# A change to a kernel

A Trainium2 kernel in raw Bass. Each change is traced through the code before it is run; then its result is given, and at the end why.

## The inputs

From the reference program:

~~~python
D_MODEL = 1024
BATCH = 1
SEQ = 512
DEPTH = 1
DEC_BATCH = 1
DEC_SEQ = 32
PAST_LEN = 256
CHUNK = 64
Q_BLOCK = 128
HEAD_DIM = 64
N_HEADS_A = 8
N_HEADS_B = 8
WIDTH_A = N_HEADS_A * HEAD_DIM
WIDTH_B = N_HEADS_B * HEAD_DIM
IDX_HEADS = 8
IDX_DIM = 64
TOPK_MAX = 256
ROPE_THETA = 500000.0
EPS = 1e-6
NEG_INF = -1e30
D_IN = 4 * WIDTH_A + IDX_HEADS * IDX_DIM + IDX_DIM + IDX_HEADS + 4 * WIDTH_B + 2 * D_MODEL
kernel_name = "dsa_stickbreaking_gated_hybrid_step"
_drawn_inputs = setup_inputs
def setup_inputs(seed: int = 0) -> dict:
    key = jax.random.key(seed)
    ks = jax.random.split(key, 16)
    nrm = lambda k, shape, scale: jax.random.normal(k, shape, jnp.float32) * scale
    return {
        "x_prompt": nrm(ks[0], (BATCH, SEQ, D_MODEL), 1.0),
        "x_sample": nrm(ks[1], (DEC_BATCH, DEC_SEQ, D_MODEL), 1.0),
        "cache_a_k": nrm(ks[2], (DEPTH, DEC_BATCH, PAST_LEN, N_HEADS_A, HEAD_DIM), 1.0),
        "cache_a_v": nrm(ks[3], (DEPTH, DEC_BATCH, PAST_LEN, N_HEADS_A, HEAD_DIM), 1.0),
        "cache_idx_k": nrm(ks[4], (DEPTH, DEC_BATCH, PAST_LEN, IDX_DIM), 1.0),
        "cache_b_k": nrm(ks[5], (DEPTH, DEC_BATCH, PAST_LEN, N_HEADS_B, HEAD_DIM), 1.0),
        "cache_b_v": nrm(ks[6], (DEPTH, DEC_BATCH, PAST_LEN, N_HEADS_B, HEAD_DIM), 1.0),
        "norm_g": 1.0 + nrm(ks[7], (DEPTH, D_MODEL), 0.02),
        "w_in": nrm(ks[8], (DEPTH, D_MODEL, D_IN), D_MODEL ** -0.5),
        "q_norm_g": 1.0 + nrm(ks[9], (DEPTH, HEAD_DIM), 0.02),
        "k_norm_g": 1.0 + nrm(ks[10], (DEPTH, HEAD_DIM), 0.02),
        "idx_k_norm_g": 1.0 + nrm(ks[11], (DEPTH, IDX_DIM), 0.02),
        "w_a_out": nrm(ks[12], (DEPTH, WIDTH_A, D_MODEL), WIDTH_A ** -0.5),
        "w_b_out": nrm(ks[13], (DEPTH, WIDTH_B, D_MODEL), WIDTH_B ** -0.5),
        "w_o": nrm(ks[14], (DEPTH, D_MODEL, D_MODEL), D_MODEL ** -0.5),
    }
def setup_inputs(seed=0):
    import zlib
    import numpy as np
    out = dict(_drawn_inputs(seed))
    spreads = {}
    factors = {'cache_b_k': 3.033, 'norm_g': 2.844, 'q_norm_g': 8.0, 'idx_k_norm_g': 2.759}
    for name, (base, spread) in spreads.items():
        noise = np.random.default_rng([zlib.crc32(name.encode()), seed]).standard_normal(out[name].shape)
        drawn = base * np.exp(spread * noise) if base else spread * noise
        out[name] = __import__('jax').numpy.asarray(drawn.astype(out[name].dtype))
    for name, factor in factors.items():
        out[name] = (out[name] * factor).astype(out[name].dtype)
    return out
~~~

## The kernel

This version passes the check below. Parts that the changes do not touch are left out, as marked.

~~~python
from contextlib import ExitStack
import numpy as np
import concourse.bass as bass
from concourse import mybir
F32 = mybir.dt.float32
F32R = mybir.dt.float32r
BF16 = mybir.dt.bfloat16
ALU = mybir.AluOpType
ACT = mybir.ActivationFunctionType
AX = mybir.AxisListType
P = 128
D = 1024
KC = D // P
SEQ, DEC, PAST = 512, 32, 256
NT = SEQ + DEC
HALF_NT = NT // 2
H, HD = 8, 64
PAIRS = H // 2
W = H * HD
# ... lines 20 to 30 left out
UC = 256
# ... lines 32 to 44 left out
PACK = 1280
KIND = {"vb": "tm", "ka": "tm", "qa": "tm", "va": "tm", "kb": "fm", "qb": "fm", "ub": "fm", "ua": "fm"}
COL = {"vb": VB, "kb": KB, "qb": QB, "ka": KA, "qa": QA, "va": VA, "ua": UA, "ub": UB}
UNITS = [(n, KIND[n[:2]]) for n in ("vb0", "vb1", "ka0", "ka1", "kb0", "kb1", "qb0", "qb1", "ub0", "qa0", "qa1", "ub1",
# ... lines 49 to 54 left out
FAST = [f"gate{d}" for d in range(3, D // P)]
# ... lines 56 to 58 left out
U = {name: i for i, (name, _) in enumerate(UNITS)}
GROUPS = []
# ... lines 61 to 68 left out
def groups_of(*names):
    return [g for n in names for g in range(FIRST_GROUP[U[n]], LAST_GROUP[U[n]] + 1)]
STEPS = [(p, blocks) for p in range(PAIRS) for blocks in ((3,), (2,), (1, 0))]
N_STEPS = len(STEPS) + 1
# ... lines 73 to 76 left out
B_SLOTS = 2 * (N_STEPS + 2)
B_FILL = groups_of("qb1", "ub0", "qa0", "qa1", "ub1", "ua0", "ua1")[:B_SLOTS]
POST_B = groups_of("va0")
A_FILL = groups_of("va1", "gate0", "gate1")
U_GROUPS = groups_of("ub0", "ub1", "ua0", "ua1")
assert DOT_FILL + PRE_B + B_FILL + POST_B + A_FILL == list(range(FIRST_GROUP[U["vb1"]] + 4, len(GROUPS)))
# ... lines 83 to 86 left out
TWOS = (N_STEPS + 1) // 2
def a_fill(d):
    return A_FILL[2 * d:2 * d + 2]
def steps_of(d):
    return [t for t in (2 * d, 2 * d + 1) if 0 <= t < N_STEPS]
# ... lines 92 to 102 left out
for _g in range(len(GROUPS)):
    if _g in DOT_FILL:
        BANK.append((6, 7, 4, 5)[DOT_FILL.index(_g) % 4])
    elif _g in PRE_B:
        BANK.append((6, 7, 2, 3)[PRE_B.index(_g) % 4])
    elif _g in B_FILL:
        BANK.append((7, 2, 3)[B_FILL.index(_g) % 3])
    elif _g in POST_B:
        BANK.append((7, 6)[POST_B.index(_g) % 2])
    elif _g in A_FILL:
        _k = A_FILL.index(_g)
# ... lines 114 to 126 left out
def raw_count(u):
    return 16 * (u // 2 + 1)
# ... lines 129 to 132 left out
def sample_units(name):
    return sum(UNITS[v][1] == "tm" for v in range(U[name] + 1))
def big_index(u):
    return sum(kind != "mix" for _, kind in UNITS[:u])
ITEMS = ([("iq", p) for p in range(PAIRS)] + [("ik", 0), ("is", 0)]
# ... lines 138 to 142 left out
ITEM_BANK = [n % 6 for n in range(len(ITEMS))]
# ... lines 144 to 149 left out
OUT_BANK = [4, 5, 6, 7, 0, 1, 2, 3]
FORMS = {"b11": 0, "t1": 1, "t3": 2, "t2": 3, "t4": 4, "b22": 5, "b21": 6}
QUAD = {"b11": 0, "b12": 1, "b22": 2, "b21": 3}
PARTS = [("b11",), ("t1", "t3"), ("t2", "t4"), ("b22", "b21")]
QUARTER = KC * UC // 4
SLOT = 7 * QUARTER
# ... lines 156 to 161 stand in the diff
def build(nc, x_kw_qi, cache_a_k, cache_a_v, cache_idx_k, cache_b_k, cache_b_v, q_norm_g, k_norm_g,
          idx_k_norm_g, rope_const, w_units, w_mixes,
          y_fm, new_a_k_p, new_a_v_p, new_idx_k_p, new_b_k_fm, new_b_v_p,
          new_a_k_s, new_a_v_s, new_idx_k_s, new_b_v_s):
    with ExitStack() as ctx:
        place = [(nc.sbuf_base + 63) // 64 * 64]
        def sb_at(name, cols, dt, at):
            return nc.alloc_sbuf_tensor_at(name, [P, cols], dt, offset=at)
        def sb(name, cols, dt=F32):
            at = place[0]
            place[0] += (4 * cols + 31) // 32 * 32
            return sb_at(name, cols, dt, at)
        def sem(name):
            return ctx.enter_context(nc.semaphore(name))
        def by(c, ap):
            return ap.rearrange("p (c n) -> p c n", c=c)
        xhi = by(KC, sb("xhi", KC * NT, F32R)[:, :])
        xlo = by(KC, sb("xlo", KC * NT, F32R)[:, :])
        raw = by(2, sb("raw", 2 * KC * UC)[:, :])
# ... lines 181 to 186 left out
        q_flat = sb("q_flat", H * NT)[:, :]
        qP = by(PAIRS, q_flat[:, 0:PAIRS * NT])
        at_k = place[0]
        kT = by(PAIRS, sb("kT", PAIRS * KEYS)[:, :])
        at_tm = place[0]
# ... lines 192 to 197 left out
        wk_flat = sb("wk", 5 * PACK)[:, :]
        wk = by(5, wk_flat)
# ... lines 200 to 204 left out
        bias = sb("bias", PACK)[:, :]
# ... lines 206 to 230 left out
        stages = [by(4, sb_at(f"stage{k}", 4 * CHUNK_COLS, F32, at)[:, :]) for k, at in enumerate((at_tm, at_wk))]
        fhi = by(KC, sb_at("fhi", KC * FIRST, F32R, at_v)[:, :])
        flo = by(KC, sb_at("flo", KC * FIRST, F32R, at_v + 4 * KC * FIRST)[:, :])
        assert at_v + 8 * KC * FIRST <= at_tm and 16 * CHUNK_COLS <= 16 * PACK
# ... lines 235 to 240 left out
        iq_flat = sb_at("iq_flat", H * NT, F32R, at_q)[:, :]
# ... lines 242 to 244 left out
        ikT = by(2, sb_at("ikT", 2 * KEYS, F32R, at_k)[:, :])
        relus = by(4, wk_flat[:, 0:4 * SEQ])
        sig = wk_flat[:, 0:2048].rearrange("p (d r n) -> p d r n", d=2, r=2)
        rest = wk_flat[:, 2048:4096].rearrange("p (d r n) -> p d r n", d=2, r=2)
        aT = wk_flat[:, 4096:6144].rearrange("p (d r n) -> p d r n", d=2, r=2)
        start_z = wk_flat[:, 6144:6400].bitcast(BF16)
        later = start_z[:, 3 * P:4 * P]
        prob = wk_flat[:, 0:2048].rearrange("p (d r n) -> p d r n", d=2, r=2)
        probT = wk_flat[:, 2048:4096].rearrange("p (d r n) -> p d r n", d=2, r=2)
        v_flat = sb_at("gates_v", 7 * W, F32, at_v)[:, :]
        gates = ([by(2, wk_flat[:, c:c + 2 * NT]) for c in (4096, 4096 + 2 * NT, 0, 2 * NT, 4 * NT)]
                 + [by(2, v_flat[:, c:c + 2 * NT]) for c in (0, 2 * NT, 4 * NT)])
        ohi_a = by(PAIRS, sb_at("ohi_a", PAIRS * NT, F32R, at_tm)[:, :])
        ohi_b = by(PAIRS, sb_at("ohi_b", PAIRS * NT, F32R, at_bias)[:, :])
        olo = by(2 * PAIRS, sb_at("olo", 2 * PAIRS * NT, F32R, at_o)[:, :])
        mhi, mlo = xhi, xlo
        res = by(KC, sb_at("res", KC * NT, F32, at_q)[:, :])
        half_x = KC // 2 * HALF_NT
        s_hi, s_lo = {}, {}
# ... lines 264 to 277 stand in the diff
        assert at_q + 8 * SLOT <= at_tm and at_whi + 8 * SLOT <= at_v
        PS = ctx.enter_context(nc.psum_tensor("PS", [P, 8 * 512], F32))
        ps = by(8, PS[:, :])
        flat = PS[:, :]
        x_in = [sem(f"x_in{c}") for c in range(KC)]
        f_in, x0_in, x_hi0 = sem("f_in"), sem("x0_in"), sem("x_hi0")
        raw_ready = [sem("raw_ready0"), sem("raw_ready1")]
        const_in, cache_i_in, cache_bk_in, cache_bv_in, cache_ak_in, cache_av_in, res_in = (
            sem(n) for n in ("const_in", "cache_i_in", "cache_bk_in", "cache_bv_in", "cache_ak_in", "cache_av_in",
                             "res_in"))
        w_hi, w_lo, const_ready = (sem(n) for n in ("w_hi", "w_lo", "const_ready"))
        x_sq, x_added, x_ss, x_mean, x_rs = (sem(n) for n in ("x_sq", "x_added", "x_ss", "x_mean", "x_rs"))
        x_hi, x_lo, f_hi, f_lo, x_st = (sem(n) for n in ("x_hi", "x_lo", "f_hi", "f_lo", "x_st"))
        f_hi0, chunk_done, xs_scaled, xn_hi, xn_lo = (
            sem(n) for n in ("f_hi0", "chunk_done", "xs_scaled", "xn_hi", "xn_lo"))
        kw_done, kw_raw_out, qi_done, qi_out, qi_rows = (
            sem(n) for n in ("kw_done", "kw_raw_out", "qi_done", "qi_out", "qi_rows"))
        r_wide_ready, rb_done, rb_out = (sem(n) for n in ("r_wide_ready", "rb_done", "rb_out"))
        sample_rows, group_done, group_act, group_dve = (
            sem(n) for n in ("sample_rows", "group_done", "group_act", "group_dve"))
        kw_tr, kw_out, ki_ss, ki_rs, i_rows = (sem(n) for n in ("kw_tr", "kw_out", "ki_ss", "ki_rs", "i_rows"))
        item_done, item_hi, item_lo, item_out = (sem(n) for n in ("item_done", "item_hi", "item_lo", "item_out"))
        dot_done, relu_done, acc_done = (sem(n) for n in ("dot_done", "relu_done", "acc_done"))
        topk_step, bias_done, bias_rep = (sem(n) for n in ("topk_step", "bias_done", "bias_rep"))
        k_rows, q_rows = sem("k_rows"), sem("q_rows")
        squared, summed_up, rooted, neg_done = (sem(n) for n in ("squared", "summed_up", "rooted", "neg_done"))
        z_begun, z_done, sig_done, scan_done, a_done, at_done, at_out, pv_done, pv_out = (
            sem(n) for n in ("z_begun", "z_done", "sig_done", "scan_done", "a_done", "at_done", "at_out", "pv_done", "pv_out"))
        lg_done, mx_done, e_done, p_done, pt_done, pt_out, av_done, av_out = (
            sem(n) for n in ("lg_done", "mx_done", "e_done", "p_done", "pt_done", "pt_out", "av_done", "av_out"))
# ... lines 308 to 315 stand in the diff
        st_ki, st_kb, st_vb, st_ka, st_va, st_y = (sem(n) for n in ("st_ki", "st_kb", "st_vb", "st_ka", "st_va", "st_y"))
        act_chain, dve_chain, pool_chain = sem("act_chain"), sem("dve_chain"), sem("pool_chain")
        def wview(buf, uu):
            return by(2 * EC if UNITS[uu][1] == "mix" else KC, buf[:, uu % 2, 0:unit_cols(uu)])
        def rows_p(ap):
            ap = ap.rearrange("a b s h d -> (a b s) (h d)") if len(ap.shape) == 5 else ap.rearrange("a b s d -> (a b s) d")
# ... lines 322 to 324 left out
        def halved(h):
            return slice(HALF_NT * h, HALF_NT * (h + 1))
# ... lines 327 to 334 left out
        def group_out_wait(eng, g):
            eng.wait_ge(group_act if ON_ACT[g] else group_dve, outs_by(ON_ACT[g], g))
# ... lines 337 to 340 left out
        def _(sp):
            def load_unit(name):
                uu = U[name]
                if uu >= 2 and UNITS[uu - 2][1] == "fast":
                    sp.wait_ge(f_lo_done, len(PARTS) * (fast_index(uu - 2) + 1))
                elif uu >= 2:
                    sp.wait_ge(w_lo, direct_index(uu - 2) + 1)
                src = w_mixes[int(name[3:])] if UNITS[uu][1] == "mix" else w_units[big_index(uu)]
                sp.dma_start(raw[:, uu % 2, 0:unit_cols(uu)], src).then_inc(raw_ready[uu % 2], 16)
# ... lines 350 to 372 left out
            group_out_wait(sp, LAST_GROUP[U["vb1"]])
# ... lines 374 to 381 left out
            group_out_wait(sp, LAST_GROUP[U["kb1"]])
# ... lines 383 to 386 left out
            sp.dma_start(rows_p(new_a_k_p), tm[:, 0:4, W:2 * W]).then_inc(st_ka, 16)
            sp.dma_start(rows_s(new_a_k_s), tm[0:DEC, 4, W:2 * W]).then_inc(st_ka, 16)
            for name in ("ua0", "ua1", "va0", "va1"):
                load_unit(name)
            sp.wait_ge(z_done, N_STEPS)
# ... lines 392 to 394 left out
            sp.wait_ge(pv_done, N_STEPS)
# ... lines 396 to 398 left out
            group_out_wait(sp, LAST_GROUP[U["va1"]])
            sp.dma_start(rows_p(new_a_v_p), vals[:, 0:4, :]).then_inc(st_va, 16)
            sp.dma_start(rows_s(new_a_v_s), vals[0:DEC, 6, :]).then_inc(st_va, 16)
# ... lines 402 to 404 left out
            for name, _ in UNITS[U["gate2"]:]:
                load_unit(name)
                if name == "mix2":
                    sp.wait_ge(f_done, len(PRODUCTS) * len(FAST))
                    sp.dma_start(res, x_kw_qi.rearrange("c p n -> p c n")[:, :, 1:FIRST_AT]).then_inc(res_in, 16)
            for g in range(2 * KC):
                e, h = divmod(g, 2)
                sp.wait_ge(y_out, g + 1)
                sp.dma_start(y_fm[:, e, halved(h)], res[:, e, halved(h)]).then_inc(st_y, 16)
# ... lines 414 to 418 left out
        def _(pe):
# ... lines 420 to 482 left out
            def group(g):
                uu, part = GROUPS[g]
# ... lines 485 to 488 left out
                if bank_before(g) is not None:
                    group_out_wait(pe, bank_before(g))
# ... lines 491 to 525 left out
            def item(n):
# ... lines 527 to 539 left out
                last.then_inc(item_done, 1)
# ... lines 541 to 559 left out
            def z(t):
# ... lines 561 to 565 left out
                if t < len(STEPS) and t % 3 == 0:
                    group_out_wait(pe, FIRST_GROUP[U[f"qb{t // 6}"]] + 2 * (t // 3 % 2) + 1)
# ... lines 568 to 632 left out
            for t in range(N_STEPS + 2):
# ... lines 634 to 636 left out
                if t >= 2:
                    if t == 2:
                        group_out_wait(pe, max(g for g in range(B_FILL[0]) if BANK[g] == 6))
                        pe.wait_ge(cache_bv_in, 16)
                        pe.wait_ge(sample_rows, sample_units("vb1"))
                        group_out_wait(pe, LAST_GROUP[U["vb1"]])
# ... lines 643 to 651 left out
            pe.wait_ge(sig_done, N_STEPS)
            pe.wait_ge(at_out, N_STEPS)
            for bank in (2, 3):
                group_out_wait(pe, max(g for g in B_FILL if BANK[g] == bank))
# ... lines 656 to 664 left out
            def logits(t):
                if t == 0:
                    pe.wait_ge(item_out, len(ITEMS) - len(I_ITEMS))
                if t >= 2:
                    pe.wait_ge(mx_done, t - 1)
# ... lines 670 to 688 left out
                last.then_inc(lg_done, 1)
# ... lines 690 to 702 left out
            def weigh_a(t):
                if t == 0:
                    group_out_wait(pe, LAST_GROUP[U["va0"]])
                    group_out_wait(pe, A_FILL[1])
                if t == 2 * 3:
                    group_out_wait(pe, LAST_GROUP[U["va1"]])
# ... lines 709 to 714 left out
            for d in range(TWOS):
                fill = a_fill(d)
                for t in steps_of(d):
                    if d >= 2 and t == 2 * d:
                        group_out_wait(pe, a_fill(d - 1)[1])
                    logits(t)
                for k in range(2):
                    if d >= 1:
                        turn(2 * d - 2 + k, prob, p_done, pt_out, pt_done)
                    if k == 1 and d >= 1:
                        pe.wait_ge(mx_done, 2 * d + 1)
# ... lines 726 to 742 left out
            def fast_gate(i):
                banks = FAST_BANKS[i % 2]
                for n, form, block_, b in PRODUCTS:
                    part = [form in p for p in PARTS].index(True)
                    pe.wait_ge(f_lo_done, len(PARTS) * i + part + 1)
# ... lines 748 to 752 left out
                    elif n == "p5":
                        if i == 0:
                            pe.wait_ge(s_low, 3)
# ... lines 756 to 763 left out
                    elif n == "p7":
                        pe.wait_ge(f_act, 4 * i + 3)
                        if i == 0:
                            pe.wait_ge(s3_low, 1)
                    elif n == "p2":
                        if i >= 2:
                            pe.wait_ge(f_dve, 3 * (i - 2) + 3)
                        else:
                            pe.wait_ge(pt_out, N_STEPS)
# ... lines 773 to 786 left out
            def mix(d):
                uu = U[f"mix{d}"]
                pe.wait_ge(w_lo, direct_index(uu) + 1)
                if d == 0:
                    pe.wait_ge(f_dve, 3 * len(FAST))
                elif d == 1:
                    pe.wait_ge(f_act, 4 * len(FAST))
# ... lines 794 to 819 left out
            pe.wait_ge(w_lo, direct_index(U["out0"]) + 1)
# ... lines 821 to 826 left out
            for g in range(3, 2 * KC):
                if g % 4 == 0:
                    pe.wait_ge(w_lo, direct_index(U[f"out{g // 4}"]) + 1)
# ... lines 830 to 833 left out
        def _(act):
            chain = [0]
            def link(ins):
                chain[0] += 1
                ins.then_inc(act_chain, 1)
                act.wait_ge(act_chain, chain[0])
            def w_high(name):
                uu = U[name]
                act.wait_ge(raw_ready[uu % 2], raw_count(uu))
                if uu >= 2:
# ... lines 844 to 847 left out
                    elif kind == "fast":
                        act.wait_ge(f_done, len(PRODUCTS) * (len(FAST) - 1))
# ... lines 850 to 854 left out
                act.activation(whi[:, uu % 2, 0:n], raw[:, uu % 2, 0:n], ACT.Copy).then_inc(w_hi, 1)
# ... lines 856 to 858 left out
            for c in range(KC):
                if c == 0:
                    act.wait_ge(x0_in, 16)
                    act.activation(xhi[:, 0, halved(0)], x_of(0)[:, halved(0)], ACT.Copy, scale=gain_of(0)).then_inc(x_hi0, 1)
# ... lines 863 to 866 left out
                if c == 0:
                    act.activation(xhi[:, 0, halved(1)], x_of(0)[:, halved(1)], ACT.Copy, scale=gain_of(0)).then_inc(x_hi, 1)
                else:
                    act.activation(xhi[:, c, :], x_of(c), ACT.Copy, scale=gain_of(c)).then_inc(x_hi, 1)
# ... lines 871 to 885 left out
            def normed_high(c):
# ... lines 887 to 891 left out
                act.activation(xhi[:, c, :], x_of(c), ACT.Copy).then_inc(xn_hi, 1)
# ... lines 893 to 896 left out
            for h in range(2):
                act.wait_ge(kw_done, h + 1)
                act.activation(kw_raw[:, halved(h)], ps[0:KW, 6 + h, 0:HALF_NT], ACT.Copy).then_inc(kw_raw_out, 1)
# ... lines 900 to 911 left out
            def evacuate(g):
                uu, part = GROUPS[g]
# ... lines 914 to 940 left out
            def sigmoid_u(g):
                k = U_GROUPS.index(g)
                act.wait_ge(group_done, g + 1)
                if k >= 1:
                    group_out_wait(act, U_GROUPS[k - 1])
# ... lines 946 to 949 left out
            def filled(g):
                if ON_ACT[g]:
                    evacuate(g)
                elif UNITS[GROUPS[g][0]][0][0] == "u":
                    sigmoid_u(g)
                unit_next(g)
# ... lines 956 to 958 left out
            for n in I_ITEMS:
                kind, p = ITEMS[n]
                act.wait_ge(item_done, n + 1)
# ... lines 962 to 987 left out
            def square_tile(t, c, k, name):
                n = TILES[t][1]
                group_out_wait(act, FIRST_GROUP[U[name]] + t)
# ... lines 991 to 995 left out
            for k, g in enumerate(PRE_B):
                filled(g)
# ... lines 998 to 1035 left out
            for t in range(N_STEPS + 2):
                mine = b_fill(t)
                if t < N_STEPS:
                    sigmoids(t)
                if t + 1 < N_STEPS:
                    begin_z(t + 1)
                filled(mine[0])
                query_squares(2 * t)
                if 1 <= t <= N_STEPS:
                    turned(t - 1, aT, at_done, pv_done, at_out)
                filled(mine[1])
                query_squares(2 * t + 1)
            def item(n):
                kind, p = ITEMS[n]
                act.wait_ge(item_done, n + 1)
# ... lines 1051 to 1055 left out
                elif kind == "ak":
                    ins = act.activation(kT[:, p, 0:SEQ], bank, ACT.Copy)
                elif kind == "qs":
# ... lines 1059 to 1062 left out
            filled(POST_B[0])
            for n in K_ITEMS:
                item(n)
            filled(POST_B[1])
# ... lines 1067 to 1069 left out
            for g in POST_B[2:-1]:
                filled(g)
            evacuate(POST_B[-1])
            def exps(t):
                act.wait_ge(mx_done, t + 1)
# ... lines 1075 to 1077 left out
                for r in range(2):
                    for i in step_blocks(t):
                        o, n = (0, SKEYS) if i == "s" else (BLOCK_COL[i], n_keys(i))
                        pr = prob[:, t % 2, r, o:o + n]
                        last = act.activation(pr, pr, ACT.Exp, bias=nmx[:, k:k + 1], accum_out=esum[:, k:k + 1])
                        k += 1
# ... lines 1084 to 1090 stand in the diff
            def high_a(c):
                if c == 0:
                    act.wait_ge(f_done, len(PRODUCTS) * (len(FAST) - 1) + AT["p7"])
# ... lines 1094 to 1099 stand in the diff
            act.wait_ge(st_ka, 32)
            def filled_a(d, k):
                for g in a_fill(d)[k:k + 1]:
                    if ON_ACT[g]:
                        evacuate(g)
            for d in range(TWOS):
                now, ago = steps_of(d), steps_of(d - 1)
                if ago:
                    turned(ago[0], probT, pt_done, av_done, pt_out)
                exps(now[0])
                if d == TWOS - 1:
                    act.activation(top[:, 0, 0:2], unity, ACT.Sigmoid)
                filled_a(d, 0)
                if ago:
                    turned(ago[1], probT, pt_done, av_done, pt_out)
                filled_a(d, 1)
                if len(now) == 2:
                    exps(now[1])
                if d == 0:
                    unit_next(POST_B[-1])
# ... lines 1120 to 1127 stand in the diff
                    act.wait_ge(raw_ready[uu % 2], raw_count(uu))
                    if i >= 2:
                        act.wait_ge(f_done, len(PRODUCTS) * (i - 1))
                    elif i == 1:
# ... lines 1132 to 1137 stand in the diff
                    src = raw[:, uu % 2, QUARTER * QUAD[first]:QUARTER * QUAD[first] + n]
                else:
                    act.wait_ge(t_done, 3 * i + (1 if first == "t1" else 3))
                    src = slots_t[i % 2][:, o:o + n]
                act.activation(slots_hi[i % 2][:, o:o + n], src, ACT.Copy).then_inc(f_hi_done, 1)
            turned(N_STEPS - 1, probT, pt_done, av_done, pt_out)
            fast_high(0, 0)
            act.wait_ge(pt_done, N_STEPS)
            act.wait_ge(gates_done, gates_counted(EARLY_GATES, 0))
            act.activation(by(2, gates[EARLY_GATES][:, 0, :]), ps[:, 0:2, 0:HALF_NT], ACT.Sigmoid).then_inc(gates_sig, 1)
            for part in range(1, len(PARTS)):
# ... lines 1149 to 1155 stand in the diff
                bank = ps[:, FAST_BANKS[i % 2]["b" if product == "p5" else "a"], 0:HALF_NT]
                act.activation(gates[EARLY_GATES + 1 + i][:, f, halved(h)], bank, ACT.Copy).then_inc(f_act, 1)
            def next_high(i, part):
                if i + 1 < len(FAST):
                    fast_high(i + 1, part)
                elif part in (1, 3):
                    w_high(f"mix{part // 2}")
            for i in range(len(FAST)):
# ... lines 1164 to 1172 left out
                if i == len(FAST) - 1:
# ... lines 1174 to 1176 left out
                if i < EARLY_GATES:
                    group_out_wait(act, LAST_GROUP[U[f"gate{i}"]])
# ... lines 1179 to 1190 left out
        def _(dve):
            chain = [0]
            def link(ins):
                chain[0] += 1
                ins.then_inc(dve_chain, 1)
                dve.wait_ge(dve_chain, chain[0])
            def w_low(name):
                uu = U[name]
                dve.wait_ge(w_hi, direct_index(uu) + 1)
                n = unit_cols(uu)
                dve.tensor_tensor(wlo[:, uu % 2, 0:n], raw[:, uu % 2, 0:n], whi[:, uu % 2, 0:n].bitcast(F32),
                                  ALU.subtract).then_inc(w_lo, 1)
            def x_low(c):
# ... lines 1204 to 1208 left out
                dve.scalar_tensor_tensor(xlo[:, c, :], x_of(c), gain_of(c), xhi[:, c, :].bitcast(F32),
                                         ALU.mult, ALU.subtract).then_inc(x_lo, 1)
# ... lines 1211 to 1214 left out
                dve.tensor_tensor(flo[:, c, :], first_of(c), fhi[:, c, :].bitcast(F32), ALU.subtract).then_inc(f_lo, 1)
            def x_sums(c):
# ... lines 1217 to 1219 left out
                else:
                    dve.wait_ge(x_added, c)
                    last = dve.tensor_tensor(x_sum[:, 0:NT], x_sum[:, 0:NT], x_square[:, c % 4, :], ALU.add)
                    if c < KC - 1:
                        last.then_inc(x_added, 1)
                    else:
                        link(last)
# ... lines 1227 to 1235 left out
            dve.tensor_scalar(xss[:, 0:4], ps[:, 5, 0:8:2], 1.0 / D, EPS, ALU.mult, ALU.add)
            dve.tensor_scalar(xss[0:2 * DEC, 4:5], ps[0:2 * DEC, 5, 8:9], 1.0 / D, EPS, ALU.mult, ALU.add).then_inc(x_mean, 1)
# ... lines 1238 to 1243 left out
            for c in range(KC):
# ... lines 1245 to 1247 left out
                dve.tensor_tensor(xlo[:, c, :], x_of(c), xhi[:, c, :].bitcast(F32), ALU.subtract).then_inc(xn_lo, 1)
# ... lines 1249 to 1303 left out
            dve.tensor_tensor(ikT[:, 1, SEQ:SEQ + PAST], past_i, ikT[:, 0, SEQ:SEQ + PAST].bitcast(F32),
                              ALU.subtract).then_inc(item_lo, 1)
# ... lines 1306 to 1308 left out
            def evacuate(g):
# ... lines 1310 to 1315 left out
                else:
                    dve.wait_ge(u_sig, U_GROUPS.index(g) + 1)
                    su = suA if name[1] == "a" else suB
                    ins = dve.tensor_tensor(su[:, 2 * int(name[2]) + f, halved(h)], bank, silu_tmp, ALU.mult)
                ins.then_inc(group_dve, 1)
            def filled(g):
                if not ON_ACT[g]:
                    evacuate(g)
# ... lines 1324 to 1365 left out
            for n, (h, b) in enumerate(DOTS):
                dve.wait_ge(relu_done, n + 1)
                if b == "s":
                    for k in range(4):
# ... lines 1370 to 1373 left out
                        else:
                            if k == 0:
                                dve.wait_ge(acc_done, n)
                            ins = dve.scalar_tensor_tensor(scores(b), r, w, scores(b), ALU.mult, ALU.add)
# ... lines 1378 to 1384 left out
                else:
                    dve.wait_ge(acc_done, n)
                    dve.scalar_tensor_tensor(scores(b), r, w, scores(b), ALU.mult, ALU.add).then_inc(acc_done, 1)
                if h == H - 1:
                    dve.wait_ge(acc_done, n + 1)
                    if b == 3:
                        link(dve.memset(scores(3)[0:CHUNK, n_keys(3) - CHUNK:n_keys(3)], NEG))
# ... lines 1392 to 1398 left out
            link(dve.memset(bias[:, QOFF[0]:QOFF[0] + P], 0.0))
            link(dve.memset(bias[0:CHUNK, QOFF[0] + CHUNK:QOFF[0] + P], NEG))
            def mean_squares(t, k):
# ... lines 1402 to 1405 left out
                link(dve.tensor_reduce(nss[0:n, t, :], squares[k % 2][0:n, :].rearrange("p (h d) -> p h d", h=H), AX.X, ALU.add))
                dve.tensor_scalar(nss[0:n, t, :], nss[0:n, t, :], 1.0 / HD, EPS, ALU.mult, ALU.add).then_inc(summed_up, 1)
            def half_heads(n, t0, t1, c, half):
                return heads(n, t0, t1, c + half * W // 2, 4)
            def norm_scale(c, half):
                for n, t0, t1 in ((P, 0, 4), (DEC, 4, 5)):
                    v = half_heads(n, t0, t1, c, half)
                    root = nrs[0:n, t0:t1, 4 * half:4 * half + 4].unsqueeze(3).to_broadcast([n, t1 - t0, 4, HD])
                    last = dve.tensor_tensor(v, v, root, ALU.mult)
                link(last)
            def norm_gain(c, half, a):
                for n, t0, t1 in ((P, 0, 4), (DEC, 4, 5)):
                    v = half_heads(n, t0, t1, c, half)
                    gain = gk[0:n, a, :].unsqueeze(1).unsqueeze(1).to_broadcast([n, t1 - t0, 4, HD])
                    last = dve.tensor_tensor(v, v, gain, ALU.mult)
                link(last)
# ... lines 1422 to 1427 left out
            for k, g in enumerate(PRE_B):
# ... lines 1429 to 1433 left out
                elif k < K_SCALE + 2:
                    dve.wait_ge(rooted, 5)
                    norm_scale(W, k - K_SCALE)
                elif k < K_SCALE + 4:
# ... lines 1438 to 1448 left out
            def weighed(n, done, out, c0, su):
                dve.wait_ge(done, 3 * n + 3 if n < PAIRS else N_STEPS)
                group_out_wait(dve, U_GROUPS[(0 if c0 else 2 * PAIRS) + (2 * n + 2 if n < PAIRS else 2 * PAIRS) - 1])
                if n < PAIRS:
                    ins = dve.tensor_tensor(oT[:, c0 + n, 0:SEQ], ps[:, 6, :], su[:, n, 0:SEQ], ALU.mult)
                else:
                    ins = dve.tensor_tensor(oT[:, c0:c0 + PAIRS, SEQ:NT], by(PAIRS, ps[:, 6, 0:PAIRS * DEC]),
                                            su[:, :, SEQ:NT], ALU.mult)
                ins.then_inc(out, 1)
            def query_norms(slot):
                if slot == 0:
                    rotate_tiles(W, False)
                    dve.sem_inc(k_rows, 1)
# ... lines 1462 to 1470 left out
                if slot == Q_ROTATE + 5:
                    rotate_tiles(0, False)
                    dve.sem_inc(q_rows, 1)
            for t in range(N_STEPS + 2):
# ... lines 1475 to 1477 left out
                if t < N_STEPS:
                    scan(t)
                for k in range(2):
                    fill(mine[k])
                    if rounds_done != ROUNDS:
                        topk_half()
                        if rounds_done == ROUNDS:
# ... lines 1485 to 1492 stand in the diff
                    dve.wait_ge(pt_done, t - 1)
                if t == len(STEPS):
                    dve.wait_ge(bias_rep, 64)
                bank, k = 2 * (t % 2), 4 * (t % 2)
                for r in range(2):
                    for i in step_blocks(t):
                        if i == "s":
                            o, n, mask = 0, SKEYS, bias_r
                        else:
                            o, n, mask = BLOCK_COL[i], n_keys(i), bias[:, QOFF[i]:QOFF[i] + n_keys(i)]
                        last = dve.tensor_tensor_reduce(prob[:, t % 2, r, o:o + n], ps[:, bank + r, o:o + n], mask, 1.0, -3e38,
                                                        ALU.add, ALU.max, mx[:, k:k + 1])
                        k += 1
                link(last)
                k0 = 4 * (t % 2)
                dve.tensor_scalar(nmx[:, k0:k], mx[:, k0:k], -1.0, None, ALU.mult).then_inc(mx_done, 1)
            def normed(t):
# ... lines 1510 to 1512 left out
                link(dve.reciprocal(rsum[:, k:k + 2 * len(blocks)], esum[:, k:k + 2 * len(blocks)]))
# ... lines 1514 to 1516 left out
                        pr = prob[:, t % 2, r, o:o + n]
                        last = dve.tensor_scalar(pr, pr, rsum[:, k:k + 1], None, ALU.mult)
                        k += 1
                last.then_inc(p_done, 1)
            def o_low(c):
# ... lines 1522 to 1532 stand in the diff
                    for g in a_fill(d - 1):
                        unit_next(g)
                normed(now[0])
                for g in fill_d[0:1]:
                    filled(g)
                if len(now) == 2:
                    masked(now[1])
                if d >= 1 and ends_pair(2 * d - 2):
                    weighed((2 * d - 2) // 3, av_done, av_out, 0, suA)
                for g in fill_d[1:2]:
# ... lines 1543 to 1548 stand in the diff
                if part == 1:
                    dve.wait_ge(t_done, 3 * i + 2)
                uu, first = U[FAST[i]], PARTS[part][0]
                o, n = QUARTER * FORMS[first], QUARTER * len(PARTS[part])
                lo, hi = slots_lo[i % 2][:, o:o + n], slots_hi[i % 2][:, o:o + n].bitcast(F32)
                if first in QUAD:
                    src = raw[:, uu % 2, QUARTER * QUAD[first]:QUARTER * QUAD[first] + n]
                else:
# ... lines 1557 to 1562 stand in the diff
            dve.wait_ge(s3_high, 1)
            dve.tensor_tensor(s_lo["s3"], s3_sum, s_hi["s3"].bitcast(F32), ALU.subtract).then_inc(s3_low, 1)
            def added(i, product, copied, f, h):
                dve.wait_ge(f_act, 4 * i + copied)
                dve.wait_ge(f_done, len(PRODUCTS) * i + AT[product])
                bank = ps[:, FAST_BANKS[i % 2][{"p3": "b", "p7": "a", "p2": "c"}[product]], 0:HALF_NT]
                v = gates[EARLY_GATES + 1 + i][:, f, halved(h)]
                dve.tensor_tensor(v, v, bank, ALU.add).then_inc(f_dve, 1)
            def next_low(i, part):
                if i + 1 < len(FAST):
                    fast_low(i + 1, part)
                elif part in (1, 3):
                    w_low(f"mix{part // 2}")
            for i in range(len(FAST)):
# ... lines 1577 to 1587 left out
            for d in range(D // P):
# ... lines 1589 to 1598 left out
                dve.tensor_tensor(gates[d][:, 0, :], gates[d][:, 0, :], gates[d][:, 1, :], ALU.add).then_inc(mixed, 1)
                dve.wait_ge(m_hi, d + 1)
                dve.tensor_tensor(mlo[:, d, :], gates[d][:, 0, :], mhi[:, d, :].bitcast(F32), ALU.subtract).then_inc(m_lo, 1)
                w_low(f"mix{d + 2}" if d + 2 < D // P else f"out{d + 2 - D // P}")
            dve.wait_ge(res_in, 16)
            for g in range(2 * KC):
                e, h = divmod(g, 2)
                dve.wait_ge(y_done, g + 1)
                v = res[:, e, halved(h)]
                dve.tensor_tensor(v, v, ps[:, OUT_BANK[g % 8], 0:HALF_NT], ALU.add).then_inc(y_out, 1)
# ... lines 1609 to 1611 left out
        def _(pool):
            chain = [0]
            def link(ins):
                chain[0] += 1
                ins.then_inc(pool_chain, 1)
                pool.wait_ge(pool_chain, chain[0])
# ... lines 1618 to 1624 left out
            def inverse_root(out, sums, cols):
                link(pool.tensor_scalar(sums, sums, 1.0 / HD, EPS, ALU.mult, ALU.add))
                return pool.tensor_tensor(out, sums, halves[0:sums.shape[0], 0:cols], ALU.pow)
            for c in range(KC):
                pool.wait_ge(x_lo, c + 1)
                pool.tensor_copy(xst[:, c, 0:DEC], xhi[:, c, SEQ:NT].bitcast(F32))
                pool.tensor_copy(xst[:, c, DEC:2 * DEC], xlo[:, c, SEQ:NT].bitcast(F32)).then_inc(x_st, 1)
            pool.wait_ge(const_in, 64)
            pool.tensor_scalar(gk[:, 0, :], gk[:, 0, :], HD ** -0.5, 0.0, ALU.mult, ALU.add).then_inc(const_ready, 1)
# ... lines 1634 to 1636 left out
            pool.tensor_copy(xst[:, :, 0:DEC], xhi[:, :, SEQ:NT].bitcast(F32))
            pool.tensor_copy(xst[:, :, DEC:2 * DEC], xlo[:, :, SEQ:NT].bitcast(F32)).then_inc(x_st, 1)
# ... lines 1639 to 1641 left out
            pool.tensor_tensor(tm[0:DEC, 4, 0:W], tm[0:DEC, 4, 0:W], qi_low, ALU.add).then_inc(qi_rows, 1)
            link(pool.tensor_copy(ident_b, ident))
            pool.memset(later_s, NEG)
            pool.memset(start_z[:, 0:3 * P], 0.0)
            link(pool.memset(later, NEG))
            for p in range(PAIRS):
                v = later_s[DEC * p:DEC * p + DEC, :]
                link(pool.affine_select(v, v, [[1, DEC]], ALU.is_ge, 0.0, base=0, channel_multiplier=-1))
            pool.affine_select(later, later, [[1, P]], ALU.is_ge, 0.0, base=0, channel_multiplier=-1).then_inc(const_ready, 1)
            def add_sample(name):
                group_out_wait(pool, LAST_GROUP[U[name]])
# ... lines 1653 to 1658 left out
                pool.tensor_tensor(dst, dst, low_part[0:DEC, :], ALU.add).then_inc(sample_rows, 1)
# ... lines 1660 to 1666 left out
            def filled(g):
                name = UNITS[GROUPS[g][0]][0]
                if UNITS[GROUPS[g][0]][1] == "tm" and g == LAST_GROUP[U[name]]:
                    add_sample(name)
# ... lines 1671 to 1675 left out
            for g in DOT_FILL:
                filled(g)
            for k, g in enumerate(PRE_B):
                filled(g)
                if K_SQUARE + 2 <= k < K_SQUARE + 7:
                    roots(k - K_SQUARE - 2)
            for t in range(N_STEPS + 2):
                mine = b_fill(t)
                if t < N_STEPS:
                    weights(t)
                for k in range(2):
# ... lines 1687 to 1725 stand in the diff
                both = slots_t[i % 2][:, QUARTER * FORMS["t1"]:QUARTER * (FORMS["t1"] + 2)]
                pool.tensor_tensor(both, raw[:, uu % 2, QUARTER:3 * QUARTER], raw[:, uu % 2, 0:2 * QUARTER],
                                   ALU.subtract).then_inc(t_done, 1)
                pool.wait_ge(t_done, 3 * i + 1)
# ... lines 1730 to 1741 stand in the diff
        "idx_k_norm_g", "rope_const", "w_units", "w_mixes"]
_OUTS = [(P, KC, NT),
         (1, 1, SEQ, H, HD), (1, 1, SEQ, H, HD), (1, 1, SEQ, HD), (P, PAIRS, NT), (1, 1, SEQ, H, HD),
         (1, 1, DEC, H, HD), (1, 1, DEC, H, HD), (1, 1, DEC, HD), (1, 1, DEC, H, HD)]
def rope_tables():
    half = HR
# ... lines 1748 to 1758 left out
def laid_out(inputs):
# ... lines 1760 to 1764 left out
    for name, kind in UNITS:
# ... lines 1766 to 1768 left out
        elif kind == "fast":
# ... lines 1770 to 1772 left out
        elif kind == "gate":
            c = P * int(name[4:])
            units.append(by_partition(np.concatenate([w_in[:, GA + c:GA + c + P], w_in[:, GB + c:GB + c + P]], axis=1)))
        elif kind == "out":
# ... lines 1777 to 1787 left out
def kernel(**inputs):
# ... lines 1789 to 1802 left out
    for i, shape in enumerate(_OUTS):
# ... lines 1804 to 1813 left out
~~~

## The check

Each version is built for the chip and then run in the instruction-level simulator with its race detector on. The run must end, and the outputs must be finite and agree with the reference within bounds. A version can fail by a data race, a semaphore race, a deadlock, NaN or inf, wrong values, a read of memory that it has not written, or a refusal by the build. The simulator fills memory that was never written with NaN and refuses most reads of bytes that still belong to an earlier tile.

## Change 1, to the kernel above

~~~diff
--- before.py
+++ after.py
@@ -156,6 +156,7 @@
 PRODUCTS = [("p1", "b11", "x11", "a"), ("p5", "t1", "s1", "b"), ("p6", "t2", "s2", "a"), ("p3", "b22", "s4", "b"),
             ("p7", "t3", "s3", "a"), ("p2", "b21", "x12", "c"), ("p4", "t4", "x22", "a")]
 AT = {n: k + 1 for k, (n, _, _, _) in enumerate(PRODUCTS)}
+SUM_STEPS = (0, 1, 3)
 FAST_BANKS = [{"a": 0, "b": 2, "c": 4}, {"a": 1, "b": 3, "c": 5}]
 def n_keys(b):
     return SKEYS if b == "s" else P * (b + 1)
@@ -264,14 +265,15 @@
         for k, n in enumerate(("s1", "s2", "s4")):
             s_hi[n] = by(KC // 2, sb_at(f"{n}_hi", half_x, F32R, at_tm + 8 * k * half_x)[:, :])
             s_lo[n] = by(KC // 2, sb_at(f"{n}_lo", half_x, F32R, at_tm + 8 * k * half_x + 4 * half_x)[:, :])
-        s_sum = {n: by(KC // 2, sb_at(f"{n}_sum", half_x, F32, at_tm + 8 * k * half_x + 4 * half_x)[:, :])
-                 for k, n in enumerate(("s1", "s2", "s4"))}
-        high_sum = by(KC // 2, sb_at("high_sum", half_x, F32, at_tm)[:, :])
+        s_sum = {n: by(KC // 2, v) for n, v in (("s1", wk_flat[:, 4096:4096 + half_x]),
+                                                ("s2", wk_flat[:, 4096 + half_x:4096 + 2 * half_x]),
+                                                ("s4", q_flat[:, PAIRS * NT:PAIRS * NT + half_x]),
+                                                ("s3", q_flat[:, PAIRS * NT + half_x:PAIRS * NT + 2 * half_x]))}
         assert at_tm + 24 * half_x <= at_wk
         for n, c, h in (("x11", 0, 0), ("x12", 4, 0), ("s3", 0, 1), ("x22", 4, 1)):
             s_hi[n] = xhi[:, c:c + KC // 2, HALF_NT * h:HALF_NT * (h + 1)]
             s_lo[n] = xlo[:, c:c + KC // 2, HALF_NT * h:HALF_NT * (h + 1)]
-        s3_sum = by(KC // 2, v_flat[:, 4 * NT:4 * NT + half_x])
+        s3_sum = by(KC // 2, bias[:, 0:half_x])
         slots_hi = [sb_at(f"slot_hi{k}", SLOT, F32R, at)[:, :] for k, at in enumerate((at_q, at_whi))]
         slots_lo = [sb_at(f"slot_lo{k}", SLOT, F32R, at + 4 * SLOT)[:, :] for k, at in enumerate((at_q, at_whi))]
         slots_t = [sb_at(f"slot_t{k}", SLOT, F32, at + 4 * SLOT)[:, :] for k, at in enumerate((at_q, at_whi))]
@@ -308,8 +310,8 @@
         u_sig, o_hi, o_lo, q_turned = (sem(n) for n in ("u_sig", "o_hi", "o_lo", "q_turned"))
         gates_done, gates_sig, mix_done, mix_used, mixed, m_hi, m_lo = (
             sem(n) for n in ("gates_done", "gates_sig", "mix_done", "mix_used", "mixed", "m_hi", "m_lo"))
-        s_summed, s_high, s_low, s3_summed, s3_high, s3_low = (
-            sem(n) for n in ("s_summed", "s_high", "s_low", "s3_summed", "s3_high", "s3_low"))
+        s_summed, s_high, s_low, s3_moved, s3_high, s3_low = (
+            sem(n) for n in ("s_summed", "s_high", "s_low", "s3_moved", "s3_high", "s3_low"))
         t_done, f_hi_done, f_lo_done, f_done, f_act, f_dve, f_sig = (
             sem(n) for n in ("t_done", "f_hi_done", "f_lo_done", "f_done", "f_act", "f_dve", "f_sig"))
         y_done, y_out = sem("y_done"), sem("y_out")
@@ -1084,7 +1086,7 @@
                 last.then_inc(e_done, 1)
             def high_b(c):
                 if c == 0:
-                    act.wait_ge(mx_done, N_STEPS)
+                    act.wait_ge(s3_low, 1)
                     act.wait_ge(sample_rows, sample_units("va1"))
                 act.wait_ge(pv_out, 5)
                 act.activation(ohi_b[:, c, :], oT[:, PAIRS + c, :], ACT.Copy).then_inc(o_hi, 1)
@@ -1094,6 +1096,9 @@
                 act.wait_ge(av_out, PAIRS + 1)
                 act.activation(ohi_a[:, c, :], oT[:, c, :], ACT.Copy).then_inc(o_hi, 1)
             def sum_high(k):
+                if k == 0:
+                    act.wait_ge(item_done, len(ITEMS))
+                    group_out_wait(act, U_GROUPS[-1])
                 act.wait_ge(s_summed, k + 1)
                 n = ("s1", "s2", "s4")[k]
                 act.activation(s_hi[n], s_sum[n], ACT.Copy).then_inc(s_high, 1)
@@ -1120,8 +1125,8 @@
                 for g in a_fill(d):
                     if g != A_FILL[-1]:
                         unit_next(g)
-                if d in (3, 4, 5):
-                    sum_high(d - 3)
+                if d in SUM_STEPS:
+                    sum_high(SUM_STEPS.index(d))
             def fast_high(i, part):
                 uu = U[FAST[i]]
                 if part == 0:
@@ -1132,6 +1137,8 @@
                         act.wait_ge(gates_done, gates_counted(EARLY_GATES, 1))
                     else:
                         act.wait_ge(lg_done, N_STEPS)
+                        act.wait_ge(s3_moved, 1)
+                        act.wait_ge(s_low, 3)
                 first = PARTS[part][0]
                 o, n = QUARTER * FORMS[first], QUARTER * len(PARTS[part])
                 if first in QUAD:
@@ -1149,7 +1156,7 @@
                 fast_high(0, part)
             act.wait_ge(gates_done, gates_counted(EARLY_GATES, 1))
             act.activation(by(2, gates[EARLY_GATES][:, 1, :]), ps[:, 2:4, 0:HALF_NT], ACT.Sigmoid).then_inc(gates_sig, 1)
-            act.wait_ge(s3_summed, 1)
+            act.wait_ge(s3_moved, 1)
             act.activation(s_hi["s3"], s3_sum, ACT.Copy).then_inc(s3_high, 1)
             def taken(i, product, f, h):
                 act.wait_ge(f_done, len(PRODUCTS) * i + AT[product])
@@ -1485,8 +1492,36 @@
                             topk_end()
                     query_norms(2 * t + k)
             weighed(PAIRS, pv_done, pv_out, PAIRS, suB)
-            for g in POST_B:
+            def x_part(n, part):
+                c, h = {"11": (0, 0), "12": (4, 0), "21": (0, 1), "22": (4, 1)}[n]
+                return (xhi, xlo)[part][:, c:c + KC // 2, halved(h)].bitcast(F32)
+            def sum_x(out, a, b, op):
+                link(dve.tensor_tensor(out, a, b, op))
+            def x_sums_of(n):
+                v = s_sum[n]
+                if n == "s1":
+                    sum_x(v, x_part("21", 0), x_part("22", 0), ALU.add)
+                    sum_x(v, v, x_part("21", 1), ALU.add)
+                    sum_x(v, v, x_part("22", 1), ALU.add)
+                elif n == "s2":
+                    sum_x(v, s_sum["s1"], x_part("11", 0), ALU.subtract)
+                    sum_x(v, v, x_part("11", 1), ALU.subtract)
+                elif n == "s4":
+                    sum_x(v, x_part("12", 0), s_sum["s2"], ALU.subtract)
+                    sum_x(v, v, x_part("12", 1), ALU.add)
+                else:
+                    sum_x(v, x_part("11", 0), x_part("21", 0), ALU.subtract)
+                    sum_x(v, v, x_part("11", 1), ALU.add)
+                    sum_x(v, v, x_part("21", 1), ALU.subtract)
+                dve.sem_inc(s_summed, 1)
+            for k, g in enumerate(POST_B):
                 fill(g)
+                if k >= 1:
+                    x_sums_of(("s1", "s2", "s4", "s3")[k - 1])
+            def sum_low(k):
+                dve.wait_ge(s_high, k + 1)
+                n = ("s1", "s2", "s4")[k]
+                dve.tensor_tensor(s_lo[n], s_sum[n], s_hi[n].bitcast(F32), ALU.subtract).then_inc(s_low, 1)
             def masked(t):
                 dve.wait_ge(lg_done, t + 1)
                 if t >= 2:
@@ -1522,11 +1557,30 @@
                 dve.wait_ge(o_hi, c + 1)
                 n, hi = (PAIRS + c, ohi_b[:, c, :]) if c < PAIRS else (c - PAIRS, ohi_a[:, c - PAIRS, :])
                 dve.tensor_tensor(olo[:, n, :], oT[:, n, :], hi.bitcast(F32), ALU.subtract).then_inc(o_lo, 1)
+            def third_moved():
+                dve.wait_ge(mx_done, N_STEPS)
+                dve.tensor_copy(s3_sum, s_sum["s3"]).then_inc(s3_moved, 1)
+            def first_sums():
+                uu = U[FAST[0]]
+                dve.wait_ge(raw_ready[uu % 2], raw_count(uu))
+                dve.wait_ge(lg_done, N_STEPS)
+                dve.wait_ge(s3_moved, 1)
+                q = [raw[:, uu % 2, QUARTER * k:QUARTER * (k + 1)] for k in range(4)]
+                t = {n: slots_t[0][:, QUARTER * FORMS[n]:QUARTER * (FORMS[n] + 1)] for n in ("t1", "t2", "t4")}
+                both = slots_t[0][:, QUARTER * FORMS["t1"]:QUARTER * (FORMS["t1"] + 2)]
+                dve.tensor_tensor(both, raw[:, uu % 2, QUARTER:3 * QUARTER], raw[:, uu % 2, 0:2 * QUARTER],
+                                  ALU.subtract).then_inc(t_done, 1)
+                dve.wait_ge(t_done, 1)
+                dve.tensor_tensor(t["t2"], q[QUAD["b22"]], t["t1"], ALU.subtract).then_inc(t_done, 1)
+                dve.wait_ge(t_done, 2)
+                dve.tensor_tensor(t["t4"], q[QUAD["b21"]], t["t2"], ALU.subtract).then_inc(t_done, 1)
             for d in range(TWOS):
                 now, fill_d = steps_of(d), a_fill(d)
                 if d >= 2 and ends_pair(2 * d - 3):
                     weighed((2 * d - 3) // 3, av_done, av_out, 0, suA)
                 masked(now[0])
+                if d == TWOS - 1:
+                    third_moved()
                 if d == 1:
                     unit_next(POST_B[-1])
                 if d >= 1:
@@ -1543,6 +1597,8 @@
                     filled(g)
                 if len(now) == 2:
                     normed(now[1])
+                if d in SUM_STEPS:
+                    sum_low(SUM_STEPS.index(d))
             weighed(PAIRS - 1, av_done, av_out, 0, suA)
             def fast_low(i, part):
                 dve.wait_ge(f_hi_done, len(PARTS) * i + part + 1)
@@ -1557,6 +1613,7 @@
                     src = slots_t[i % 2][:, o:o + n]
                 dve.tensor_tensor(lo, src, hi, ALU.subtract).then_inc(f_lo_done, 1)
             fast_low(0, 0)
+            first_sums()
             weighed(PAIRS, av_done, av_out, 0, suA)
             for part in range(1, len(PARTS)):
                 fast_low(0, part)
@@ -1687,39 +1744,16 @@
                     filled(mine[k])
                     if Q_SQUARE + 2 <= 2 * t + k < Q_SQUARE + 7:
                         roots(2 * t + k - Q_SQUARE + 3)
-            for g in POST_B:
+            for g in POST_B + A_FILL[:5]:
                 filled(g)
-            def sums(out, a, b, op):
-                return pool.tensor_tensor(out, a, b, op)
-            def x_part(n, part):
-                c, h = {"11": (0, 0), "12": (4, 0), "21": (0, 1), "22": (4, 1)}[n]
-                return (xhi, xlo)[part][:, c:c + KC // 2, halved(h)].bitcast(F32)
-            pool.wait_ge(item_done, len(ITEMS))
-            pool.wait_ge(st_ka, 32)
-            group_out_wait(pool, U_GROUPS[-1])
-            sums(high_sum, x_part("21", 0), x_part("22", 0), ALU.add)
-            link(sums(s_sum["s1"], x_part("21", 1), x_part("22", 1), ALU.add))
-            link(sums(s_sum["s1"], s_sum["s1"], high_sum, ALU.add))
-            link(sums(s_sum["s2"], s_sum["s1"], x_part("11", 0), ALU.subtract))
-            pool.sem_inc(s_summed, 1)
-            for g in A_FILL[:5]:
-                filled(g)
-            link(sums(s_sum["s2"], s_sum["s2"], x_part("11", 1), ALU.subtract))
-            link(sums(s_sum["s4"], x_part("12", 0), s_sum["s2"], ALU.subtract))
-            pool.sem_inc(s_summed, 1)
-            sums(s_sum["s4"], s_sum["s4"], x_part("12", 1), ALU.add).then_inc(s_summed, 1)
-            for k, n in enumerate(("s1", "s2", "s4")):
-                pool.wait_ge(s_high, k + 1)
-                sums(s_lo[n], s_sum[n], s_hi[n].bitcast(F32), ALU.subtract).then_inc(s_low, 1)
             def weight_sums(i):
                 uu = U[FAST[i]]
                 pool.wait_ge(raw_ready[uu % 2], raw_count(uu))
                 if i >= 2:
                     pool.wait_ge(f_done, len(PRODUCTS) * (i - 1))
-                elif i == 1:
+                else:
+                    pool.wait_ge(t_done, 3)
                     pool.wait_ge(gates_done, gates_counted(EARLY_GATES, 1))
-                else:
-                    pool.wait_ge(lg_done, N_STEPS)
                 q = [raw[:, uu % 2, QUARTER * k:QUARTER * (k + 1)] for k in range(4)]
                 t = {n: slots_t[i % 2][:, QUARTER * FORMS[n]:QUARTER * (FORMS[n] + 1)]
                      for n in ("t1", "t2", "t3", "t4")}
@@ -1730,12 +1764,6 @@
                 pool.tensor_tensor(t["t2"], q[QUAD["b22"]], t["t1"], ALU.subtract).then_inc(t_done, 1)
                 pool.wait_ge(t_done, 3 * i + 2)
                 pool.tensor_tensor(t["t4"], q[QUAD["b21"]], t["t2"], ALU.subtract).then_inc(t_done, 1)
-            weight_sums(0)
-            pool.wait_ge(av_done, N_STEPS)
-            pool.wait_ge(st_va, 32)
-            link(sums(s3_sum, x_part("11", 0), x_part("21", 0), ALU.subtract))
-            link(sums(s3_sum, s3_sum, x_part("11", 1), ALU.add))
-            sums(s3_sum, s3_sum, x_part("21", 1), ALU.subtract).then_inc(s3_summed, 1)
             for i in range(1, len(FAST)):
                 weight_sums(i)
 _INS = ["x_kw_qi", "cache_a_k", "cache_a_v", "cache_idx_k", "cache_b_k", "cache_b_v", "q_norm_g", "k_norm_g",
~~~

### Trace

1. The diff, hunk by hunk.
 - `SUM_STEPS = (0, 1, 3)` is a new constant.
 - `s_sum` moves. s1 and s2 go to `wk_flat` 4096..6272, and s4 and s3 to the upper half of `q_flat`. `s3_sum` moves from `v_flat` to `bias[:, 0:half_x]`.
 - Semaphore `s3_summed` becomes `s3_moved`.
 - ACT: `high_b(0)` waits on `s3_low` instead of `mx_done`. `sum_high(0)` gains `item_done` and `U_GROUPS[-1]` waits. The calls move to d = 0, 1, 3. `fast_high(0, 0)` gains `s3_moved` and `s_low` waits. The s3 split waits on `s3_moved`.
 - DVE: gains `x_sums_of`, `sum_low`, `third_moved` and `first_sums`.
 - Pool: loses the x sums, `weight_sums(0)` and the s3 sums, with their waits on `item_done`, `st_ka`, `U_GROUPS[-1]`, `lg_done`, `av_done` and `st_va`. It gains a wait `t_done` ≥ 3.

2. Sizes. half_x = 4·272 = 1088 columns and PAIRS·NT = 2176, so s4 is `q_flat` 2176..3264 and s3 is 3264..4352, which is exactly H·NT = 4352. `bias` has 1280 columns, and 1088 fit. N_STEPS = 13 and TWOS = 7. With a tile per group, `va0` has 5 groups, matching `A_FILL[:5]` for `va1`; `POST_B` therefore gives k-1 = 0..3, one of the four names each.

3. Do s1 and s2 overwrite live `aT` or `start_z`? s1 covers 4096..5184 and s2 5184..6272, over `aT` and part of `start_z`. DVE writes them after `weighed(PAIRS, pv_done, ...)`, which waits `pv_done` ≥ 13. The matmuls that read `aT` come earlier on TensorE, where the Trainium skill's TensorE page states that matmuls complete in program order, and its z matmuls wait for `z_begun`, which ACT posts after its reads of `start_z`. `pv_done` closes it.

4. Do gate0 and gate1 overwrite s1 and s2 too soon? `gates[0]` is 4096..5184 and `gates[1]` 5184..6272. `a_fill(2)` is the last va1 group and gate0's first; gate1's first falls at d = 4. s1 is last read by `sum_low(0)` at the end of d = 0, and s2 by `sum_low(1)` at d = 1. At d = 2 ACT runs `exps(4)` before its fill, waiting `mx_done` ≥ 5, which DVE posts after those reads. A gate evacuated on DVE itself comes after `s_high`. No overlap in time.

5. Arithmetic and hazards inside `x_sums_of`: every operation goes through `link`, so each read-after-write waits on `dve_chain`. s2 = s1 − x11, s4 = x12 − s2 and s3 = x11 − x21, the old formulas in another order. All operands are SBUF tensors over 128 partitions, legal on DVE. Some other users of the upper `q_flat` half are in left-out lines.

6. Region `at_tm`: `s_hi` is written by ACT after `act.wait_ge(st_ka, 32)`, `item_done` and `U_GROUPS[-1]`. The old Pool waits have thus moved to the first new writer. `s_lo` follows `s_high`.

7. Could d = 0, 1 or 3 deadlock? DVE at the end of d waits `s_high`. ACT reaches `sum_high` after `exps(now[1])`, which needs `masked(now[1])`, earlier on DVE. `s_summed` reaches 4 before d = 0. At d = 6 `masked(12)` posts `mx_done` = 13, so `third_moved` proceeds. ACT's `fast_high(0, 0)` then finds `s3_moved` = 1 and `s_low` = 3. No cycle.

8. Slot 0: `slots_hi[0]` covers 0..3584 from `at_q`, over s4 and part of s3; ACT waits for `s_low` 3 and `s3_moved`. `fast_low(0, 0)` writes 3584..4096, over s3, after `f_hi_done` 1. `first_sums` repeats the same waits. Its t1, t2 and t4 are chained by `t_done` 1, 2, 3, and Pool waits 3 before its own increments, so no wait can be met by mixed increments.

9. `bias`: `third_moved` follows `masked(12)`, the last mask read, with `bias_rep` at 64 already met at t = 12. ACT's `ohi_b`, over the same bytes, waits `s3_low`. The s3 split on ACT is printed before the FAST loop; the call site of `high_b` is left out, so its place is not shown.

10. Now the removed waits. Pool's `pool.wait_ge(st_va, 32)` preceded `s3_summed`, and ACT waited `s3_summed` before every `taken`. Did that order anything besides `s3_sum`? `taken` writes `gates[EARLY_GATES + 1 + i]`. The list puts indices 5, 6 and 7 in `v_flat` at 0, 1088 and 2176. `gates_v` lies at `at_v` with 7·W columns, the shape of `vals` with tile 6 as the last. SP reads those bytes: `sp.dma_start(rows_p(new_a_v_p), vals[:, 0:4, :]).then_inc(st_va, 16)` covers 0..2048, and the second store reads tile 6, columns 3072..3584.

11. What orders those DMA reads before the `v_flat` gate writes now? FAST starts at gate3, so EARLY_GATES + 1 = 3 and i = 0 and 1 use wk. i = 2 writes `gates[5]`, columns 0..1088. Printed waits in `taken` are only `f_done`. `f_done` comes from PE, and none of its printed waits (`f_lo_done`, `s_low`, `s3_low`, `f_act`, `f_dve`, `pt_out`) is on `st_va`. `s3_moved` comes from `mx_done` and `bias`, again with no printed wait on `st_va`. The DMA page says that completion is not FIFO per issuing engine and that the completion semaphore is the ordering available. PE's own reads of `vals` stay ordered, since `f_done` follows the weighing matmuls.

12. Could a left-out line wait on `st_va`? Such a line on ACT or SP is possible, but none is printed; the only consumer shown was the deleted one. In the old code the transitive path through `s3_summed` made a separate one unnecessary. The suspicion stays open as a store read against an ACT write at i = 2, and again for `gates[7]`, 2176..3264, against tile 6.

13. Weighing. The new sums, their homes and their waits hold together, with no value or deadlock fault found. The lost `st_va` ordering leaves the `new_a_v` stores unordered with the fast gates' writes in `v_flat`. In time the DMA would probably finish first, so values would likely be right, but the race detector judges ordering. The forecast is a data race.

Verdict before the run: it fails with a data race (chance of passing: 30 in 100).

### Result

The version passed the check. It also gave the right result on a Trainium2 chip.

## Why change 1 passed

A near version failed with a semaphore race:

~~~text
SemaphoreRace: Pool (I-6810) increments semaphore 205:t_done from 3 to 4 and is not ordered after DVE (I-6437)'s wait for it >= 1, which can be met by DVE (I-6435) (incremented it to 1) and also by this update: on hardware the wait may pass after either.
~~~

From that version to this one:

~~~diff
--- before.py
+++ after.py
@@ -1753,4 +1753,5 @@
                     pool.wait_ge(f_done, len(PRODUCTS) * (i - 1))
                 else:
+                    pool.wait_ge(t_done, 3)
                     pool.wait_ge(gates_done, gates_counted(EARLY_GATES, 1))
                 q = [raw[:, uu % 2, QUARTER * k:QUARTER * (k + 1)] for k in range(4)]
~~~

The easiest place to break is `t_done`. The change gives it two incrementing engines: `first_sums` on DVE raises it from 0 to 3, and `weight_sums(1)` on Pool raises it from there. DVE's own `dve.wait_ge(t_done, 1)` and `dve.wait_ge(t_done, 2)` mean that t1 and t2 are written only if DVE's increments made the count.

`pool.wait_ge(t_done, 3)` keeps that true. DVE issues its third update after both of its waits, so Pool's first increment comes after them. ACT's `t_done` waits for slot 0 are safe too: any Pool increment finds all three DVE results complete.

The near version lacks only that line. Its message names Pool's increment from 3 to 4, not ordered after DVE's wait for `>= 1`. `gates_done`, still waited on there, did not order them. In that run the DVE updates came first; on a chip an early Pool increment could let DVE form t2 from an unfinished t1 (not run). The rule for increments of 1, as here, is that an increment which a wait did not count must be ordered after that wait or after the increments that it counted; the message shows one ordered after neither.

Two of the other moves can be followed in printed lines: `third_moved` follows the last `masked`, and ACT's first write to slot 0 waits for `s3_moved` and `s_low`. Some other users of the upper `q_flat` half and the call site of `high_b` are not printed.

The trace in hindsight. Steps 12 and 13 went wrong. Step 12 says that "the transitive path through `s3_summed` made a separate one unnecessary"; that was assumed from not seeing another wait. The old `s3_sum` was `v_flat[:, 4 * NT:4 * NT + half_x]`, columns 2176 to 3264, which overlap `vals` tiles 4, 5 and 6. Pool's `av_done` and `st_va` waits therefore guarded Pool's own write there. The new `s3_sum` is in `bias`, so that write and its need for those waits went together, as the diff shows.

The trace left open whether the stores are ordered before `gates[5]` and `gates[7]`. The pass shows that the checker found them ordered; step 13 turned an open question into a forecast.

Step 8 reached the right line for `t_done`, though it did not go through ACT's waits or the `3 * i + 2` wait in `fast_low`; those hold as well. Its sentence that `first_sums` repeats the same waits is false: `first_sums` waits for `s3_moved` but not for `s_low`. It is still ordered after `s_low` 3, because `fast_low(0, 0)` just before it waits for `f_hi_done`, which ACT posts after that wait.

To carry over. When part of a producer's work moves to a second engine that increments the same semaphore, check that, for each wait, every increment which it does not count is ordered after that wait or after the increments that it counts. When a buffer moves, ask first whether the removed waits guarded only the write to its old place.
